# A change to a kernel

A Trainium2 kernel in raw Bass. Each change is traced through the code before it is run; then its result is given, and at the end why.

## The inputs

From the reference program:

~~~python
D_MODEL = 1024
BATCH = 1
SEQ = 1024
DEPTH = 2
DEC_BATCH = 8
DEC_SEQ = 1
PAST_LEN = 1024
PAGE_SIZE = 128
S5_WIDTH = D_MODEL // 2
S5_GROUP = 16
S5_GROUPS = S5_WIDTH // S5_GROUP
S5_STATE = 64
MLSTM_WIDTH = D_MODEL - S5_WIDTH
MLSTM_HEAD_DIM = 128
MLSTM_HEADS = MLSTM_WIDTH // MLSTM_HEAD_DIM
MLSTM_CHUNK = 64
ATT_HEAD_DIM = 128
ATT_HEADS = D_MODEL // ATT_HEAD_DIM
ATT_KV_HEADS = 2
ATT_GROUP = ATT_HEADS // ATT_KV_HEADS
ATT_WIDTH = ATT_HEADS * ATT_HEAD_DIM
IDX_HEADS = 8
IDX_DIM = 64
TOPK_MAX = 256
Q_BLOCK = 128
D_FF = 4 * D_MODEL
EPS = 1e-6
IN0_SIZES = (S5_WIDTH, MLSTM_WIDTH, MLSTM_WIDTH, MLSTM_WIDTH, MLSTM_WIDTH, MLSTM_HEADS, MLSTM_HEADS)
IN1_SIZES = (ATT_WIDTH, ATT_KV_HEADS * ATT_HEAD_DIM, ATT_KV_HEADS * ATT_HEAD_DIM, IDX_HEADS * IDX_DIM, IDX_DIM, IDX_HEADS)
IN0_WIDTH = sum(IN0_SIZES)
IN1_WIDTH = sum(IN1_SIZES)
kernel_name = "hybrid_s5_mlstm_dsa_decoder_step"
~~~

The reference program's inputs, by name, type and shape:

~~~text
x_prompt: float32 [1, 1024, 1024]
x_sample: float32 [8, 1, 1024]
state_s5_re: float32 [8, 32, 64]
state_s5_im: float32 [8, 32, 64]
state_mlstm_c: float32 [8, 4, 128, 128]
state_mlstm_n: float32 [8, 4, 128]
state_mlstm_m: float32 [8, 4]
cache_k: float32 [80, 128, 2, 128]
cache_v: float32 [80, 128, 2, 128]
cache_kidx: float32 [80, 128, 64]
page_table: int32 [8, 8]
norm_mix: float32 [2, 1024]
norm_mlp: float32 [2, 1024]
norm_final: float32 [1024]
w_in0: float32 [1024, 2568]
s5_lam_re: float32 [32, 64]
s5_lam_im: float32 [32, 64]
s5_log_dt: float32 [32]
s5_b_re: float32 [32, 64, 16]
s5_b_im: float32 [32, 64, 16]
s5_c_re: float32 [32, 16, 64]
s5_c_im: float32 [32, 16, 64]
s5_d: float32 [512]
w_glu: float32 [512, 512]
b_glu: float32 [512]
b_igate: float32 [4]
b_fgate: float32 [4]
w_out0: float32 [1024, 1024]
w_in1: float32 [1024, 2120]
w_out1: float32 [1024, 1024]
w_up: float32 [2, 1024, 4096]
w_down: float32 [2, 4096, 1024]
~~~

## The kernel

This version passes the check below. Parts that the changes do not touch are left out, as marked.

~~~python
import math
from contextlib import ExitStack
import concourse.bass as bass
import concourse.mybir as mybir
F32 = mybir.dt.float32
F32R = mybir.dt.float32r
I32 = mybir.dt.int32
ALU = mybir.AluOpType
ACT = mybir.ActivationFunctionType
AX_X = mybir.AxisListType.X
P = 128
D = 1024
KT = D // P
T = 1024
B = 8
N = T + B
CHUNKS = 3
CH = N // CHUNKS
TB = T // P
FF_GROUPS = 4
EPS = 1e-6
S5_W = 512
G = 32
GC = 16
GS = 64
SC = 8
NC = T // SC
YW = NC + 1 + B
UW = YW + B
BW = UW + 1
QUAD = 4
MH = 4
DH = 128
MC = 128
# ... lines 35 to 39 left out
IDIM = 64
# ... lines 41 to 48 left out
        self.sem = ctx.enter_context(nc.semaphore(name))
        self.stage = stage
        self.counts = []
    def at(self, n):
        return n + sum(count for stage, count in self.counts if stage < self.stage.now)
    def passed(self, n):
        self.counts.append((self.stage.now, n))
# ... lines 56 to 58 left out
class Tiles:
    pass
# ... lines 61 to 78 left out
class Machine:
    def __init__(self, ctx, nc, ins, outs):
        self.nc, self.ctx = nc, ctx
# ... lines 82 to 88 stand in the diff
        self.layer = 0
        self.resid = sb("resid", [P, KT, N])
        self.inv_rms = sb("inv_rms", [P, N])
# ... lines 92 to 102 left out
        self.s5_d, self.b_glu, self.g_final = self.vecs[:, 32:36], self.vecs[:, 36:40], self.vecs[:, 40:48]
# ... lines 104 to 106 left out
        self.ps = [self.ps_pair[b // 2][:, (b % 2) * 512:(b % 2) * 512 + 512] for b in range(8)]
        def signal(name):
            return Signal(ctx, nc, name, self.stage)
# ... lines 110 to 112 left out
        self.set_free = signal("set_free")
# ... lines 114 to 124 left out
        self.stored = signal("stored")
# ... lines 126 to 129 left out
        self.pe_a = signal("pe_a")
# ... lines 131 to 134 left out
        self.act_a = signal("act_a")
        self.act_b = signal("act_b")
        self.act_c = signal("act_c")
        self.act_d = signal("act_d")
# ... lines 139 to 150 left out
        self.dve_a = signal("dve_a")
        self.dve_b = signal("dve_b")
        self.dve_c = signal("dve_c")
        self.dve_d = signal("dve_d")
        self.dve_e = signal("dve_e")
# ... lines 156 to 166 left out
        self.ring_out = [signal("ring_out0"), signal("ring_out1")]
# ... lines 168 to 172 left out
        self.k_out = signal("k_out")
        self.mt_in = signal("mt_in")
        self.scanned = signal("scanned")
        self.turned_back = signal("turned_back")
        self.s0_placed = signal("s0_placed")
        self.o_gated = signal("o_gated")
# ... lines 179 to 193 stand in the diff
    parts = []
    for stage in stages:
        m.stage.now += 1
        m.part = Part(m.stage.now)
        stage(m)
        m.part.tiles = m.placed()
        parts.append(m.part)
    m.part = None
    def run(engine, name):
        for part in parts:
            m.stage.now = part.number
            m.place(part.tiles)
            if name in part.programs:
                part.programs[name](engine)
    with m.nc.Block() as block:
        @block.sync
        def _(sp):
            run(sp, "sync")
        @block.gpsimd
        def _(pool):
            run(pool, "gpsimd")
        @block.tensor
        def _(pe):
            run(pe, "tensor")
        @block.scalar
        def _(act):
            run(act, "scalar")
        @block.vector
        def _(dve):
            run(dve, "vector")
def place_wide(m, name="proj", rows=20):
    m.proj = m.tile(m.right, name, [P, rows, N], side="right")
def place_in(m, layer):
# ... lines 227 to 230 left out
    if layer == 0:
        m.gates = m.tile(m.right, "gates", [36, 1, N], side="right")
# ... lines 233 to 235 left out
        place_wide(m, rows=IN1_ROWS)
# ... lines 237 to 240 left out
    m.last_hi = m.tile(m.left, "in_last_hi", [P, KT, m.last_width])
    m.last_lo = m.tile(m.left, "in_last_lo", [P, KT, m.last_width])
    if layer == 0:
        m.last_raw = m.tile(m.left, "in_last_raw", [P, KT, m.last_width])
        m.ring = [m.tile(m.left, f"in_ring{slot}_", [P, N]) for slot in range(2)]
        m.s5_work = m.tile(m.left, "s5_work", [P, 1, 16660])
        return
    m.last_raw = m.keys[:, 0, 2 * N:2 * N + KT * m.last_width].rearrange("p (k n) -> p k n", k=KT)
    m.sq = [m.keys[:, 0, N * i:N * i + N] for i in range(2)]
# ... lines 250 to 260 stand in the diff
    m.hidden = m.tile(m.left, "hidden", [P, KT, N])
def place_out(m):
    m.left.close()
# ... lines 264 to 267 left out
    m.x_hi = m.tile(m.left, "out_x_hi", [P, KT, N])
    m.x_lo = m.tile(m.left, "out_x_lo", [P, KT, N])
    m.relu = m.sq = [m.tile(m.left, f"relu_{slot}_", [P, N])[:] for slot in range(2)]
# ... lines 271 to 273 left out
def token_cols(n):
    return slice(n * CH, (n + 1) * CH)
def phase_load_x(m):
# ... lines 277 to 283 left out
    with nc.Block() as block:
# ... lines 285 to 304 left out
        def _(pe):
            pe.wait_ge(m.consts_set.sem, m.consts_set.at(1))
            for t in range(TB):
# ... lines 308 to 312 left out
                last.then_inc(m.pe_a.sem, 1)
# ... lines 314 to 319 left out
        def _(act):
# ... lines 321 to 328 left out
            act.wait_ge(m.dve_b.sem, m.dve_b.at(1))
# ... lines 330 to 335 left out
        def _(dve):
            V = nc.vector
            V.memset(m.inv_rms[:, 0:1], 0.0).then_inc(m.set_free.sem, 2)
            V.memset(m.inv_rms[:, 1:2], 0.0).then_inc(m.unit_done.sem, 2)
            V.memset(m.inv_rms[:, 2:3], 0.0).then_inc(m.w_split.sem, 2)
            V.memset(ssq, 1.0).then_inc(m.dve_b.sem, 1)
            for t in range(TB):
                dve.wait_ge(m.pe_a.sem, m.pe_a.at(t + 1))
# ... lines 344 to 380 left out
        last = m.nc.gpsimd.tensor_tensor(parts(lo[:, k]), x[:, k], hi[:, k], ALU.subtract)
# ... lines 382 to 388 left out
def unit_matmuls(pe, m, slot, j, x_hi, x_lo, ready=None):
# ... lines 390 to 395 left out
        last = product_parts(m.nc, banks, m.w_hi[:, slot, k, :], m.w_lo[:, slot, k, :], x_hi[:, k], x_lo[:, k],
                             k == 0, k == KT - 1)
# ... lines 398 to 405 left out
def low_tile(dve, m, x_hi, x_lo, gain, k, before=0):
# ... lines 407 to 409 left out
def square_tile(act, m, k, before=0):
# ... lines 411 to 413 left out
def add_square(dve, m, k, before=0):
# ... lines 415 to 429 left out
def last_tile_dve(dve, m, gain):
# ... lines 431 to 434 left out
        ins = m.nc.vector.tensor_scalar(m.inv_rms[:, token_cols(c)], m.ps[6 + c % 2][:, 0:CH], 1.0 / D, EPS, ALU.mult, ALU.add)
# ... lines 436 to 438 left out
    m.nc.vector.reciprocal(m.inv_rms[:], m.inv_rms[:]).then_inc(m.mean_set.sem, 1)
# ... lines 440 to 461 left out
def tile_final(eng, m, u):
    eng.wait_ge(m.set_free.sem, m.set_free.at(u + 3))
class Carver:
    def __init__(self, tile):
        self.flat = tile.rearrange("p a n -> p (a n)")
        self.at = 0
    def take(self, *shape, parts=P):
        n = math.prod(shape)
        ap = self.flat[0:parts, self.at:self.at + n]
        self.at += n
        assert self.at <= self.flat.shape[1], self.at
        names = "abcd"[:len(shape)]
        spec = " ".join(names)
        return ap if len(shape) == 1 else ap.rearrange(f"p ({spec}) -> p {spec}", **dict(zip(names[1:], shape[1:])))
def s5_tiles(m):
# ... lines 477 to 484 left out
    at = a.at
# ... lines 486 to 497 left out
    early = Carver(m.s5_work[:, :, at:])
    s.e = early.take(G, P)
    early = Carver(m.s5_work[:, :, at:])
# ... lines 501 to 503 left out
    early = Carver(m.s5_work[:, :, at_table:])
# ... lines 505 to 522 left out
def side_schedule():
    at = {}
# ... lines 525 to 532 left out
    for b, slot in enumerate(((11, 6), (12, 1), (12, 6), (13, 3), (15, 5), (16, 0), (16, 4), (17, 1))):
        put(*slot, "swap_in", b)
    for b, slot in enumerate(((12, 3), (13, 0), (13, 5), (14, 0), (16, 2), (16, 7), (17, 4), (17, 7))):
        put(*slot, "swap_out", b)
    for i, slot in enumerate(((14, 4), (14, 6), (15, 0), (15, 1), (15, 2), (17, 2), (17, 5), (17, 6), (18, 1), (18, 4),
                              (18, 6))):
        put(*slot, "y", i)
    put(19, 0, "fin", 0)
    put(3, 5, "c", 0)
    put(3, 7, "c", 1)
    order = [("lam", 0), ("s0", 0)]
# ... lines 544 to 549 stand in the diff
    w_out = m.ins["w_out0"].rearrange("(k p) n -> p k n", p=P)
    place_in(m, 0)
    s = s5_tiles(m)
    wg = m.last_raw[:]
    units = 20
    side_at, side_order, side_no = side_schedule()
    tri = triples()
    TWO_PI = 2 * math.pi
# ... lines 558 to 561 left out
    fin = s.spare[:, 0:3 * P]
# ... lines 563 to 567 left out
    def done(eng, *task):
        eng.wait_ge(m.side_done.sem, m.side_done.at(side_no[task] + 1))
# ... lines 570 to 573 left out
        eng.wait_ge(f.sem, f.at(n // 2 + 1))
    def both_freed(eng, *task):
        freed(eng, side_no[task])
# ... lines 577 to 583 stand in the diff
            nc.gpsimd.memset(s.u[:, :, NC:UW], 0.0).then_inc(m.u_clear.sem, 1)
            nc.gpsimd.memset(s.swap, 0.0)
            nc.gpsimd.memset(s.zeros, 0.0)
# ... lines 587 to 595 left out
            for u in range(1, units + 1):
                if u == 2:
                    pool.wait_ge(m.dma_d.sem, m.dma_d.at(32))
                    split(pool, m, wg, m.last_hi[:], m.last_lo[:]).then_inc(m.pool_a.sem, 1)
# ... lines 600 to 606 left out
        def _(sp):
            def load(u):
                load_unit(sp, m, u % 2, u // 2, w_in[:, :, u * P:u * P + P])
            def store(u):
                if u < 16:
                    sp.wait_ge(m.set_free.sem, m.set_free.at(u + 3))
# ... lines 613 to 615 left out
                sp.dma_start(dst, m.ring[u % 2][:]).then_inc(m.ring_out[u % 2].sem, 16)
            for half in (top, bot):
                sp.dma_start(s.lam_rows[:, 0, half], m.ins["s5_lam_re"]).then_inc(m.dma_a.sem, 16)
                sp.dma_start(s.lam_rows[:, 1, half], m.ins["s5_lam_im"]).then_inc(m.dma_a.sem, 16)
# ... lines 620 to 627 left out
            for part, name in enumerate(("re", "im")):
                for half in (top, bot):
                    sp.dma_start(s.b_in[half, part], m.ins["s5_b_" + name].rearrange("g s c -> s g c")
                                 ).then_inc(m.dma_e.sem, 16)
            sp.dma_start(m.spill, m.resid[:]).then_inc(m.x_stored.sem, 16)
# ... lines 633 to 636 left out
            load(2)
            load(3)
            for u in range(units):
# ... lines 640 to 645 stand in the diff
                sp.wait_ge(m.ring_out[slot].sem, m.ring_out[slot].at(16 * units // 2))
        @block.tensor
        def _(pe):
# ... lines 649 to 681 left out
            def k(half):
                begin("k", half)
                pe.wait_ge(m.e_set.sem, m.e_set.at(G // QUAD))
# ... lines 685 to 706 left out
            def y(i):
                begin("y", i)
                if i == 0:
                    pe.wait_ge(m.mt_in.sem, m.mt_in.at(16 * SC))
                    pe.wait_ge(m.s0_placed.sem, m.s0_placed.at(1))
                pe.wait_ge(m.turned_back.sem, m.turned_back.at((tri[i][1] - 1) // QUAD + 1))
# ... lines 713 to 717 left out
            def final(_):
                begin("fin", 0)
                pe.wait_ge(m.turned_back.sem, m.turned_back.at(G // QUAD))
# ... lines 721 to 745 left out
            pe.wait_ge(m.set_free.sem, m.set_free.at(units + 1))
# ... lines 747 to 749 left out
            last.then_inc(m.pe_a.sem, 1)
        @block.scalar
        def _(act):
# ... lines 753 to 757 left out
            nc.scalar.activation(s.dt, s.dt, ACT.Exp).then_inc(m.act_a.sem, 1)
            act.wait_ge(m.dve_b.sem, m.dve_b.at(1))
            nc.scalar.activation(s.tmp[:, 0, :], s.tmp[:, 0, :], ACT.Exp).then_inc(m.act_b.sem, 1)
# ... lines 761 to 763 left out
            y_channel = m.y_dram.rearrange("(g c) n -> c g n", c=GC)
            def load_u():
                act.wait_ge(m.ring_out[0].sem, m.ring_out[0].at(32))
                act.wait_ge(m.ring_out[1].sem, m.ring_out[1].at(32))
                act.wait_ge(m.u_clear.sem, m.u_clear.at(1))
                for step in range(SC):
                    rows = slice(P - GC * step - GC, P - GC * step)
                    act.dma_start(s.u[rows, :, 0:NC], by_channel[:, :, NC * step:NC * step + NC]).then_inc(m.u_in.sem, 16)
                act.dma_start(s.u[P - GC:P, :, NC + 1:YW], by_channel[:, :, T:N]).then_inc(m.u_in.sem, 16)
                act.dma_start(s.u[0:GC, :, YW:UW], by_channel[:, :, T:N]).then_inc(m.u_in.sem, 16)
# ... lines 774 to 776 left out
            def k(half):
                done(act, "k", half)
                nc.scalar.copy(s.kall[:, half * (G // 2):(half + 1) * (G // 2)].rearrange("p g c -> p (g c)"),
                               bank("k", half)[:, 0:G // 2 * GC]).then_inc(free("k", half), 1)
# ... lines 781 to 787 left out
            def m1(i):
# ... lines 789 to 792 left out
                if g1 == G:
                    act.wait_ge(m.k_out.sem, m.k_out.at(16 * (SC + 1)))
                    for j in range(SC):
                        act.dma_start(s.mt[GC * j:GC * j + GC], m.k_dram[:, :, GC * j:GC * j + P]).then_inc(m.mt_in.sem, 16)
            def y(i):
                done(act, "y", i)
                g0, g1 = tri[i]
                nc.scalar.copy(s.u[:, g0:g1, 0:YW], bank("y", i)[:, 0:YW * (g1 - g0)].rearrange("p (g n) -> p g n", n=YW)
                               ).then_inc(free("y", i), 1)
                for half in range(2):
                    g = slice(half * (G // 2), (half + 1) * (G // 2))
                    if g0 < g.stop <= g1:
                        both_freed(act, "y", i)
                        for step in range(SC):
                            act.dma_start(y_channel[:, g, NC * step:NC * step + NC], s.u[GC * step:GC * step + GC, g, 0:NC]
                                          ).then_inc(m.y_out.sem, 16)
                        act.dma_start(y_channel[:, g, T:N], s.u[0:GC, g, NC + 1:YW]).then_inc(m.y_out.sem, 16)
            def final(_):
                done(act, "fin", 0)
                out = bank("fin", 0)
                nc.scalar.copy(fin[0:G, 0:P], out[0:G, 0:P])
                nc.scalar.copy(fin[:, P:3 * P], out[:, P:3 * P]).then_inc(m.fin_set.sem, 1)
                act.wait_ge(m.fin_set.sem, m.fin_set.at(1))
                for part, name in enumerate(("re", "im")):
                    act.dma_start(m.outs["p_s5_" + name].rearrange("b g s -> (b g) s"), fin[0:G, GS * part:GS * part + GS]
                                  ).then_inc(m.stored.sem, 16)
                    act.dma_start(m.outs["s_s5_" + name].rearrange("(a b) g s -> (b g) a s", a=2),
                                  fin[:, P:3 * P].rearrange("p (a n) -> p a n", a=2)[:, :, GS * part:GS * part + GS]
                                  ).then_inc(m.stored.sem, 16)
            def gate(u):
                act.wait_ge(m.set_free.sem, m.set_free.at(u + 3))
                nc.scalar.activation(m.ring[u % 2][:], m.ring[u % 2][:], ACT.Sigmoid).then_inc(m.o_gated.sem, 1)
            kinds = {"et": et, "k": k, "m1": m1, "y": y, "fin": final}
            load_u()
            for u in range(2, units):
                for step in range(KT):
# ... lines 829 to 836 stand in the diff
        def _(dve):
            V = nc.vector
            V.tensor_scalar(root, ssq, 1.0 / D, EPS, ALU.mult, ALU.add)
            V.drain()
            V.reciprocal(root, root).then_inc(m.mean_set.sem, 1)
# ... lines 842 to 848 left out
            V.tensor_copy(m.inv_rms[:, 0:512], m.ps[6][:])
            V.tensor_copy(m.inv_rms[:, 512:T], m.ps[7][:]).then_inc(m.evac_a.sem, 1)
            dve.wait_ge(m.mean_part.sem, m.mean_part.at(2))
            V.tensor_copy(m.inv_rms[:, T:N], m.ps[6][:, 0:B]).then_inc(m.evac_a.sem, 1)
            V.drain()
            def evac(u):
                dve.wait_ge(m.unit_done.sem, m.unit_done.at(u + 1))
                if u >= 2:
                    dve.wait_ge(m.ring_out[u % 2].sem, m.ring_out[u % 2].at(16 * (u // 2)))
                out = m.ring[u % 2]
                for c in range(CHUNKS):
                    src, r, dst = m.ps[3 * (u % 2) + c][:, 0:CH], m.inv_rms[:, token_cols(c)], out[:, token_cols(c)]
                    if u < 4:
                        w = CH // SC if c < 2 else NC - 2 * (CH // SC)
                        c0 = c * (CH // SC)
                        if c == 2:
                            V.tensor_tensor(out[:, T:N], src[:, SC * w:CH], r[:, SC * w:CH], ALU.mult)
                        dst = out[:, 0:T].rearrange("p (s c) -> p c s", s=SC)[:, c0:c0 + w, :]
                        src, r = (t[:, 0:SC * w].rearrange("p (c s) -> p c s", s=SC) for t in (src, r))
                    last = V.tensor_tensor(dst, src, r, ALU.mult)
                last.then_inc(m.set_free.sem, 1)
# ... lines 870 to 881 left out
            def angles():
# ... lines 883 to 885 left out
                dve.wait_ge(m.act_a.sem, m.act_a.at(1))
                V.tensor_tensor(s.tmp[:, 0, :], s.lam[:, 0, :], s.dt, ALU.mult).then_inc(m.dve_b.sem, 1)
# ... lines 888 to 903 left out
            def powers():
                dve.wait_ge(m.act_b.sem, m.act_b.at(1))
# ... lines 906 to 963 left out
            def samples():
                done(dve, "s0", 0)
                rows = bank("s0", 0).rearrange("p (t b g) -> p t b g", t=2, b=B)
# ... lines 967 to 1008 left out
            def c_first():
                done(dve, "c", 0)
                done(dve, "c", 1)
                rows = [bank("c", part).rearrange("p (g c) -> p g c", g=G) for part in range(2)]
# ... lines 1013 to 1018 left out
            def c_quad(i):
                rows = [bank("c", part).rearrange("p (g c) -> p g c", g=G)[:, quad(i)] for part in range(2)]
# ... lines 1021 to 1074 left out
            def rotate_back(b):
# ... lines 1076 to 1082 left out
                V.tensor_tensor(x, x, t, ALU.add).then_inc(m.turned_back.sem, 1)
# ... lines 1084 to 1127 left out
            evac(14)
            table_level(1, 6)
            rotate(4)
            evac(15)
            rotate(5)
            rotate_back(4)
            rotate(6)
            rotate_back(5)
            evac(16)
# ... lines 1137 to 1149 stand in the diff
    m.dma_b.passed(64)
    m.dma_c.passed(48)
    m.dma_d.passed(32)
    m.dma_e.passed(64)
    m.x_stored.passed(16)
    m.stored.passed(64)
    m.o_gated.passed(4)
    m.u_in.passed(16 * 10)
    m.k_out.passed(16 * (SC + 1))
    m.mt_in.passed(16 * SC)
    m.y_out.passed(16 * 2 * (SC + 1))
    for q in (m.e_set, m.scanned, m.turned_back):
        q.passed(G // QUAD)
    m.side_done.passed(len(side_order))
    for slot, q in enumerate(m.side_free):
        q.passed(len([n for n in range(len(side_order) - 1) if n % 2 == slot]))
    for q in m.ring_out:
        q.passed(16 * units // 2)
# ... lines 1168 to 1173 left out
    units_passed(m, units)
def ml_tiles(m):
    s = m.ml = Tiles()
    a = Carver(m.ml_rows[:])
# ... lines 1178 to 1183 left out
    s.m0 = a.take(B, parts=MH)
    s.m_s = a.take(B, parts=MH)
    s.rows_s = a.take(3, B, parts=MH)
# ... lines 1187 to 1193 stand in the diff
    s.probs = [c.take(MH, MC) for _ in range(2)]
    s.q_part = [c.take(MH, MC) for _ in range(2)]
    s.h_tok = [c.take(MH, DH) for _ in range(2)]
# ... lines 1197 to 1199 left out
    s.pack = m.s5_small[:, 0, 0:T]
    x = Carver(m.s5_small[:])
# ... lines 1202 to 1213 left out
    s.tail = x.take(16, B)
    return s
def phase_ml_front(m):
# ... lines 1217 to 1238 stand in the diff
            with nc.allow_non_contiguous_dma("32 bytes a row"):
                sp.dma_start(s.tail, m.ml_dram[:, :, T:N]).then_inc(m.stored.sem, 16)
            sp.wait_ge(m.dve_d.sem, m.dve_d.at(1))
            with nc.allow_non_contiguous_dma("36 values"):
                sp.dma_start(m.outs["p_m"].rearrange("b h -> h b"), s.mx[:, T - 1:T]).then_inc(m.stored.sem, 16)
                sp.dma_start(m.outs["s_m"].rearrange("b h -> h b"), s.m_s).then_inc(m.stored.sem, 16)
# ... lines 1245 to 1250 stand in the diff
            pool.drain()
            nc.gpsimd.memset(s.mask[:, 0:T:MC], 0.0)
            nc.gpsimd.affine_select(out=s.sel, in_=s.sel, compare_op=ALU.not_equal, fill=1.0, base=0,
# ... lines 1254 to 1282 stand in the diff
                    last = nc.scalar.activation(gated[:, o, token_cols(c)], m.ps[3 * (o % 2) + c][:, 0:CH], ACT.Sigmoid,
                                                bias=m.b_glu[:, o:o + 1], scale=0.5)
                last.then_inc(m.act_d.sem, 1)
# ... lines 1286 to 1290 left out
            nc.scalar.activation(s.pack[96:100], s.mx[:, 0:T], ACT.Exp, scale=-1.0)
            nc.scalar.activation(s.decay_row, s.decay_row, ACT.Exp)
            nc.scalar.activation(s.rows_s, s.rows_s, ACT.Exp).then_inc(m.act_c.sem, 1)
            gate(2)
            gate(3)
# ... lines 1296 to 1339 stand in the diff
            V.tensor_tensor_scan(s.mx[:, 0:T], s.lf[:, 0:T], s.ig[:, 0:T], 0.0, ALU.add, ALU.max)
            V.tensor_tensor(s.tmp[:, 0:B], s.lf[:, T:N], s.m0, ALU.add)
            dve.drain()
            V.tensor_tensor(s.m_s, s.tmp[:, 0:B], s.ig[:, T:N], ALU.max)
            V.memset(s.m_prev[:, 0:1], 0.0)
            V.tensor_copy(s.m_prev[:, 1:], s.mx[:, MC - 1:T - 1:MC])
            V.tensor_tensor(s.gap, s.b[:, MC - 1:T:MC], s.mx[:, MC - 1:T:MC], ALU.subtract)
# ... lines 1347 to 1370 left out
        @block.tensor
        def _(pe):
# ... lines 1373 to 1384 stand in the diff
                pe.wait_ge(m.act_d.sem, m.act_d.at(o - 1))
                for k in range(4):
                    rows(o, k)
            pe.wait_ge(m.act_c.sem, m.act_c.at(3))
            for c in range(NMC):
                nc.tensor.matmul(m.ps[6][:, 16 * c:16 * c + 16], s.pack[:, c * MC:(c + 1) * MC], quarter, start=True, stop=True)
            for h in range(MH):
# ... lines 1392 to 1394 left out
                at = 2 * MH * NMC + 3 * B * h
                last = nc.tensor.matmul(m.ps[7][:, at:at + 3 * B], s.sel[:, h],
# ... lines 1397 to 1407 stand in the diff
    for q in (m.pool_a, m.pool_b, m.dve_d, m.pe_b):
        q.passed(1)
def phase_ml_chunks(m):
    nc = m.nc
    s = m.ml
    scale = DH ** -0.5
    ps_a, ps_s, ps_v, ps_k = m.ps[0], m.ps[1], m.ps[2], m.ps[3]
    W = DH + 1
# ... lines 1416 to 1419 left out
    loads = m.stage_in
# ... lines 1421 to 1425 left out
    with nc.Block() as block:
        @block.sync
        def _(sp):
            def stage(c):
                sp.dma_start(s.stage[c % 4], m.ml_dram[:, :, c * MC:(c + 1) * MC]).then_inc(loads[c % 4].sem, 16)
# ... lines 1431 to 1435 left out
            sp.dma_start(m.outs["s_n"].rearrange("b h k -> (b h) k"), s.n_rows[0:B * MH, 1]).then_inc(m.stored.sem, 16)
            for c in range(NMC):
                sp.wait_ge(m.dve_d.sem, m.dve_d.at(c + 1))
                sp.dma_start(m.outs["s_c"][c].rearrange("h k v -> k h v"), s.c_smp[c]).then_inc(m.state_out.sem, 16)
                if c + 4 < NMC:
                    sp.wait_ge(m.dve_e.sem, m.dve_e.at(c + 1))
                    stage(c + 4)
            sp.wait_ge(m.dve_b.sem, m.dve_b.at(NMC))
            sp.dma_start(m.outs["p_c"].rearrange("b h k v -> k (b h) v"), s.c_state[NMC % 2][:, :, 0:DH]
                         ).then_inc(m.stored.sem, 16)
            sp.wait_ge(m.act_e.sem, m.act_e.at(2))
            sp.dma_start(m.outs["p_n"].rearrange("b h k -> (b h) k"), s.n_rows[0:MH, 0]).then_inc(m.stored.sem, 16)
            sp.wait_ge(m.state_out.sem, m.state_out.at(16 * B))
            sp.wait_ge(m.stored.sem, m.stored.at(48))
        @block.tensor
        def _(pe):
            def inputs(c):
                load = loads[c % 4]
                x = s.stage[c % 4]
                pe.wait_ge(load.sem, load.at(16 * (c // 4 + 1)))
                if c >= 1:
                    pe.wait_ge(m.act_d.sem, m.act_d.at(c))
                for h in range(MH):
                    last = nc.tensor.matmul(heads(ps_a)[:, h], s.sel[:, h], s.a[:, c * MC:(c + 1) * MC], start=True, stop=True)
                last.then_inc(m.pe_a.sem, 1)
                if c >= 1:
                    pe.wait_ge(m.dve_a.sem, m.dve_a.at(c))
# ... lines 1463 to 1467 left out
                if c >= 3:
                    pe.wait_ge(m.dve_e.sem, m.dve_e.at(c - 2))
# ... lines 1470 to 1500 left out
            def gains(c):
                pe.wait_ge(m.act_b.sem, m.act_b.at(c + 1))
                pe.wait_ge(m.act_c.sem, m.act_c.at(c + 1))
                if c >= 1:
                    pe.wait_ge(m.dve_b.sem, m.dve_b.at(c))
# ... lines 1506 to 1509 left out
            def numbers(c):
                pe.wait_ge(m.dve_a.sem, m.dve_a.at(c + 1))
# ... lines 1512 to 1514 left out
                if c >= 1:
                    pe.wait_ge(m.pool_b.sem, m.pool_b.at(c))
                    pe.wait_ge(m.dve_b.sem, m.dve_b.at(c))
# ... lines 1518 to 1676 left out
    for load in loads:
# ... lines 1678 to 1755 left out
        last = nc.vector.tensor_tensor(x, m.ps[3 * slot + c][:, 0:CH], x, ALU.add)
    last.then_inc(m.set_free.sem, 1)
def phase_mlp(m, layer):
# ... lines 1759 to 1763 left out
    units = FF_GROUPS * per_group
# ... lines 1765 to 1885 left out
def phase_final(m):
# ... lines 1887 to 1893 left out
    early = 3
    def rows(t):
# ... lines 1896 to 1967 left out
Q_UNITS, KV_UNITS, QI_UNITS = 8, 4, 4
def score_width(i):
    return P * (i + 1)
def l1_tiles(m):
# ... lines 1972 to 1976 left out
    at = 2 * N + KT * (IDIM + IH)
    late = Carver(m.keys[:, :, 0:at])
    early = Carver(m.keys[:, :, at:])
# ... lines 1980 to 1995 left out
    s.after = x.take(TB)
# ... lines 1997 to 2004 left out
    s.before = x.take(B, PAGES, parts=SB)
# ... lines 2006 to 2022 left out
def phase_in1(m):
    nc = m.nc
    w_in = m.ins["w_in1"].rearrange("(k p) n -> p k n", p=P)
    units = QI_UNITS
# ... lines 2027 to 2090 left out
def phase_rows(m):
# ... lines 2092 to 2095 left out
    W = IDIM + IH
    half = TB // 2
    with nc.Block() as block:
# ... lines 2099 to 2107 left out
        def _(dve):
# ... lines 2109 to 2112 left out
            for i in range(2):
                dve.wait_ge(m.pe_a.sem, m.pe_a.at(i + 1))
                rows = m.ps[i][:, 0:half * W].rearrange("p (t w) -> p t w", w=W)
# ... lines 2116 to 2152 left out
def phase_index(m):
# ... lines 2154 to 2163 left out
    with nc.Block() as block:
# ... lines 2165 to 2172 left out
        def _(pe):
            def prompt(n):
# ... lines 2175 to 2177 left out
                half, w = h % 2, score_width(i)
                rows = slice(IDIM * half, IDIM * half + IDIM)
# ... lines 2180 to 2302 left out
def phase_topk(m):
# ... lines 2304 to 2331 left out
    units = Q_UNITS + KV_UNITS
# ... lines 2333 to 2345 left out
        at = 3 * (u % 2) if u < Q_UNITS else 0
# ... lines 2347 to 2352 left out
    with nc.Block() as block:
        @block.sync
        def _(sp):
            def load(u):
# ... lines 2357 to 2392 left out
        def _(pe):
# ... lines 2394 to 2424 left out
            def rows(t):
# ... lines 2426 to 2658 left out
def phase_attend(m):
    nc = m.nc
    s = m.l1
    scale = DH ** -0.5
# ... lines 2663 to 2688 left out
    with nc.Block() as block:
# ... lines 2690 to 2705 left out
        def _(pe):
# ... lines 2707 to 2720 left out
            def turn_probs(n):
# ... lines 2722 to 2726 left out
                half = dve_blocks(i)
# ... lines 2728 to 2780 left out
        def _(dve):
            V = nc.vector
            def mask(n):
# ... lines 2784 to 2792 left out
                V.tensor_scalar(st[:, a + 1:a + 2], st[:, a:a + 1], -scale, None, ALU.mult).then_inc(m.dve_a.sem, 1)
            def copy_t(n):
                i, h = heads[n]
                half = dve_blocks(i)
# ... lines 2797 to 2801 left out
                ins.then_inc(m.dve_b.sem, 1)
# ... lines 2803 to 2820 left out
            def sample_part(n):
# ... lines 2822 to 2828 left out
                if n == add_at:
                    dve.wait_ge(m.act_d.sem, m.act_d.at(1))
# ... lines 2831 to 2856 left out
        def _(act):
            def exps(n):
# ... lines 2859 to 2861 left out
                act.wait_ge(m.dve_a.sem, m.dve_a.at(n + 1))
                nc.scalar.activation(masked[n % 2][:, 0:w], masked[n % 2][:, 0:w], ACT.Exp, bias=st[:, a + 1:a + 2],
                                     scale=scale, accum_out=st[:, a + 2:a + 3]).then_inc(m.act_a.sem, 1)
            def copy_t(n):
                i, h = heads[n]
                half = dve_blocks(i)
# ... lines 2868 to 2870 left out
                nc.scalar.copy(probs_t[n % 2][:, half:i + 1].rearrange("p a n -> p (a n)"), by_act[:, 0:(i + 1 - half) * P]
                               ).then_inc(m.act_b.sem, 1)
            def out(n):
                i, h = heads[n]
                act.wait_ge(m.pe_d.sem, m.pe_d.at(n + 1))
                nc.scalar.copy(m.normed[:, h, i * P:(i + 1) * P], ps_ot[:, 0:P]).then_inc(m.act_c.sem, 1)
            exps(0)
            exps(1)
            for n in range(n_heads + 2):
# ... lines 2880 to 2885 left out
                if n == exp_at:
                    act.wait_ge(m.dve_d.sem, m.dve_d.at(3))
                    nc.scalar.activation(flat4, flat4, ACT.Exp, scale=scale)
                    nc.scalar.activation(flat3(s.new_p), flat3(s.new_p), ACT.Exp, scale=scale).then_inc(m.act_d.sem, 1)
    for q in (m.pe_a, m.pe_b, m.pe_c, m.pe_d, m.act_a, m.act_b, m.act_c, m.dve_a, m.dve_b, m.dve_c):
# ... lines 2891 to 2893 left out
    m.act_d.passed(1)
    for q in m.page_in:
        q.passed(16 * PAGES)
# ... lines 2897 to 2903 stand in the diff
def program(nc, ins, outs):
    with ExitStack() as ctx:
        m = Machine(ctx, nc, ins, outs)
        m.spill = nc.dram_tensor("resid_spill", [P, KT, N], F32).ap()
        m.s5_dram = nc.dram_tensor("s5_by_channel", [S5_W, N], F32).ap()
        m.y_dram = nc.dram_tensor("s5_outputs", [S5_W, N], F32).ap()
        m.ml_dram = nc.dram_tensor("ml_inputs", [P, 16, N], F32).ap()
        m.q_dram = nc.dram_tensor("query_rows", [P, AH, N], F32).ap()
        m.k_dram = nc.dram_tensor("s5_kernels", [GC, G, (2 * SC - 1) * GC], F32).ap()
        for phase in PHASES:
# ... lines 2914 to 2932 left out
    arrays, ins, outs = {}, {}, {}
# ... lines 2934 to 2936 left out
        ins[name] = nc.dram_tensor(f"in_{name}", a.shape, _mybir.dt.from_np(a.dtype), kind="ExternalInput").ap()
# ... lines 2938 to 2942 left out
~~~

## The check

Each version is built for the chip and then run in the instruction-level simulator with its race detector on. The run must end, and the outputs must be finite and agree with the reference within bounds. A version can fail by a data race, a semaphore race, a deadlock, NaN or inf, wrong values, a read of memory that it has not written, or a refusal by the build. The simulator fills memory that was never written with NaN and refuses most reads of bytes that still belong to an earlier tile. The race detector takes semaphore waits and drains, with what follows from them, as order. Queue order serves between TensorE's matmuls and transposes, except in the row-tile case below; on another engine it does not order a compute instruction's write after an earlier compute instruction's read, whatever the distance. It also counts as data races, when nothing orders them, two engines on one PSUM bank and 32-partition quadrant, reads included; two matmuls from different row tiles of one tiling mode into one bank and quadrant; and two Pool instructions in which different Q7 cores both read or both write the same 16 partitions, the cores being counted from each operand's start partition. A wait on an engine's compute instruction covers its earlier compute instructions. Most reads of SBUF or PSUM bytes last written under another tensor's name are refused, padding included.

## Change 1, to the kernel above

~~~diff
--- before.py
+++ after.py
@@ -82,7 +82,7 @@
         self.ins, self.outs = ins, outs
         self.stage = Stage()
         self.part = None
-        self.place((None,) * 12)
+        self.place((None,) * 13)
         def sb(name, shape, dt=F32):
             return ctx.enter_context(nc.sbuf_tensor(name, shape, dt))
         self.left, self.mixed, self.ahead, self.right = ExitStack(), ExitStack(), ExitStack(), ExitStack()
@@ -179,15 +179,23 @@
         self.y_out = signal("y_out")
         self.fin_set = signal("fin_set")
         self.gained = signal("gained")
+        self.glu_in = [signal(f"glu_in{k}") for k in range(4)]
+        self.glu_w_in = signal("glu_w_in")
+        self.gates_in = signal("gates_in")
+        self.skipped = signal("skipped")
+        self.squared = signal("squared")
+        self.cubed = signal("cubed")
+        self.tanh_done = signal("tanh_done")
+        self.gelu_done = signal("gelu_done")
         self.page_in = [signal(f"page_in{b}") for b in range(B)]
     def block(self):
         return self.part if self.part else self.nc.Block()
     def placed(self):
         return (self.x_hi, self.x_lo, self.h_hi, self.h_lo, self.next_hi, self.next_lo, self.relu, self.sq,
-                self.last_hi, self.last_lo, self.last_raw, self.proj)
+                self.last_hi, self.last_lo, self.last_raw, self.proj, self.ring)
     def place(self, tiles):
         (self.x_hi, self.x_lo, self.h_hi, self.h_lo, self.next_hi, self.next_lo, self.relu, self.sq,
-         self.last_hi, self.last_lo, self.last_raw, self.proj) = tiles
+         self.last_hi, self.last_lo, self.last_raw, self.proj, self.ring) = tiles
     def tile(self, stack, name, shape, side="left"):
         return stack.enter_context(self.nc.sbuf_tensor(f"{name}{self.layer}", shape, F32, side=side))
 def joined(m, *stages):
@@ -250,11 +258,21 @@
 def place_mixer(m):
     m.left.close()
     m.normed = m.tile(m.mixed, "normed", [P, KT, N])
-    m.hidden = m.tile(m.left, "hidden", [P, KT, N])
-    m.wts = m.tile(m.left, "wts", [P, 2, KT, P])
-    m.ml_rows = m.tile(m.left, "ml_rows", [P, 1, 7900])
     m.ml_ahead = m.tile(m.left, "ml_ahead", [P, 1, 2 * 16 * MC])
-    m.s5_small = m.tile(m.left, "s5_small", [P, 1, 2720])
+    m.s5_small = m.tile(m.left, "s5_small", [P, 1, KT * N - 2 * 16 * MC])
+    m.ml_rows = m.tile(m.left, "ml_rows", [P, 1, 7928])
+    m.ml_work = m.tile(m.left, "ml_work", [P, 1, 10488])
+    g = m.glu = Tiles()
+    c = Carver(m.ml_work[:])
+    late = c.take(4, N)
+    c.take(184)
+    early = c.take(4, N)
+    g.y = [early[:, 0], early[:, 1], late[:, 0], late[:, 1]]
+    g.u = [early[:, 2], early[:, 3], late[:, 2], late[:, 3]]
+    g.w = c.take(4, 4 * P)
+    x = Carver(m.resid[:])
+    g.inner = x.take(4, N)
+    g.gated = x.take(4, N)
 def place_attend(m):
     m.ahead.close()
     m.normed = m.tile(m.mixed, "normed", [P, KT, N])
@@ -544,6 +562,29 @@
     for slot in sorted(at):
         order += at[slot]
     return at, order, {task: n for n, task in enumerate(order)}
+GELU_CUBIC = 0.044715
+def gelu_load(sp, m, k):
+    sp.dma_start(m.glu.y[k], m.y_dram[k * P:(k + 1) * P]).then_inc(m.glu_in[k].sem, 16)
+    sp.dma_start(m.glu.u[k], m.s5_dram[k * P:(k + 1) * P]).then_inc(m.glu_in[k].sem, 16)
+def gelu_square(act, m, k):
+    act.wait_ge(m.skipped.sem, m.skipped.at(k + 1))
+    m.nc.scalar.activation(m.glu.inner[:, k], m.glu.y[k], ACT.Square).then_inc(m.squared.sem, 1)
+def gelu_tanh(act, m, k):
+    act.wait_ge(m.cubed.sem, m.cubed.at(k + 1))
+    m.nc.scalar.activation(m.glu.inner[:, k], m.glu.inner[:, k], ACT.Tanh, scale=GELU_CUBIC * math.sqrt(2 / math.pi)
+                           ).then_inc(m.tanh_done.sem, 1)
+def gelu_skip(dve, m, k):
+    y = m.glu.y[k]
+    dve.wait_ge(m.glu_in[k].sem, m.glu_in[k].at(32))
+    m.nc.vector.scalar_tensor_tensor(y, m.glu.u[k], m.s5_d[:, k:k + 1], y, ALU.mult, ALU.add).then_inc(m.skipped.sem, 1)
+def gelu_cube(dve, m, k):
+    inner = m.glu.inner[:, k]
+    dve.wait_ge(m.squared.sem, m.squared.at(k + 1))
+    m.nc.vector.scalar_tensor_tensor(inner, inner, 1.0 / GELU_CUBIC, m.glu.y[k], ALU.add, ALU.mult).then_inc(m.cubed.sem, 1)
+def gelu_end(dve, m, k):
+    dve.wait_ge(m.tanh_done.sem, m.tanh_done.at(k + 1))
+    m.nc.vector.scalar_tensor_tensor(m.glu.y[k], m.glu.inner[:, k], 1.0, m.glu.y[k], ALU.add, ALU.mult
+                                     ).then_inc(m.gelu_done.sem, 1)
 def phase_in0(m):
     nc = m.nc
     w_in = m.ins["w_in0"].rearrange("(k p) n -> p k n", p=P)
@@ -577,7 +618,7 @@
         freed(eng, side_no[task] - 1)
     def quad(b):
         return slice(QUAD * b, QUAD * b + QUAD)
-    with nc.Block() as block:
+    with m.block() as block:
         @block.gpsimd
         def _(pool):
             nc.gpsimd.memset(wg, 0.0).then_inc(m.pool_a.sem, 1)
@@ -640,6 +681,17 @@
                 store(u)
                 if u + 4 < units:
                     load(u + 4)
+                if u == 17:
+                    sp.wait_ge(m.y_out.sem, m.y_out.at(16 * (SC + 1)))
+                    sp.wait_ge(m.turned_back.sem, m.turned_back.at(G // QUAD))
+                    gelu_load(sp, m, 0)
+                    gelu_load(sp, m, 1)
+                if u == 18:
+                    sp.wait_ge(m.y_out.sem, m.y_out.at(16 * 2 * (SC + 1)))
+                    done(sp, "fin", 0)
+                    gelu_load(sp, m, 2)
+                    gelu_load(sp, m, 3)
+                    sp.dma_start(m.glu.w, m.ins["w_glu"].rearrange("(k p) n -> p k n", p=P)).then_inc(m.glu_w_in.sem, 16)
             for slot in range(2):
                 load_unit(sp, m, slot, units // 2, w_out[:, :, slot * P:slot * P + P])
             for slot in range(2):
@@ -829,8 +881,18 @@
                     for kind, i in side_at.get((u, step), ()):
                         if kind in kinds:
                             kinds[kind](i)
+                if u == 19:
+                    for k in range(2):
+                        gelu_tanh(act, m, k)
+                    for k in range(2, 4):
+                        gelu_square(act, m, k)
                 if u >= 16:
                     gate(u)
+                if u == 18:
+                    for k in range(2):
+                        gelu_square(act, m, k)
+            for k in range(2, 4):
+                gelu_tanh(act, m, k)
             act.wait_ge(m.y_out.sem, m.y_out.at(16 * 2 * (SC + 1)))
             act.wait_ge(m.stored.sem, m.stored.at(64))
         @block.vector
@@ -1137,13 +1199,34 @@
             rotate(7)
             rotate_back(6)
             rotate_back(7)
-            for u in range(17, units):
-                evac(u)
+            evac(17)
+            for k in range(2):
+                gelu_skip(dve, m, k)
+            evac(18)
+            for k in range(2):
+                gelu_cube(dve, m, k)
+            for k in range(2):
+                gelu_end(dve, m, k)
+            for k in range(2, 4):
+                gelu_skip(dve, m, k)
+            evac(19)
+            for k in range(2, 4):
+                gelu_cube(dve, m, k)
+            for k in range(2, 4):
+                gelu_end(dve, m, k)
             dve.wait_ge(m.pe_a.sem, m.pe_a.at(1))
             for c in range(CHUNKS):
                 for rows in (slice(0, 4), slice(32, 36)):
-                    V.tensor_tensor(m.gates[rows, 0, token_cols(c)], m.ps[c][rows, 0:CH], m.inv_rms[rows, token_cols(c)], ALU.mult)
+                    last = V.tensor_tensor(m.gates[rows, 0, token_cols(c)], m.ps[c][rows, 0:CH], m.inv_rms[rows, token_cols(c)],
+                                           ALU.mult)
+            last.then_inc(m.gates_in.sem, 1)
     m.pool_a.passed(2)
+    for q in (m.skipped, m.squared, m.cubed, m.tanh_done, m.gelu_done):
+        q.passed(4)
+    for q in m.glu_in:
+        q.passed(32)
+    m.glu_w_in.passed(16)
+    m.gates_in.passed(1)
     for q in (m.pe_a, m.pool_b, m.u_clear, m.s0_placed, m.act_a, m.act_b, m.act_c, m.dve_b, m.dve_c, m.fin_set):
         q.passed(1)
     m.dma_a.passed(80)
@@ -1187,7 +1270,7 @@
     c, e = Carver(m.resid[:]), Carver(m.ml_ahead[:])
     s.stage = [t.take(16, MC) for t in (e, e, c, c)]
     s.c_smp = [c.take(MH, DH) for _ in range(B)]
-    c = Carver(m.hidden[:])
+    c = Carver(m.ml_work[:])
     s.c_state = [c.take(MH, DH + 1) for _ in range(2)]
     s.v_ext = [c.take(MH, DH + 1) for _ in range(2)]
     s.k_tok = [c.take(MH, DH) for _ in range(2)]
@@ -1217,22 +1300,12 @@
     nc = m.nc
     place_mixer(m)
     s = ml_tiles(m)
-    w_glu = m.wts[:].rearrange("p a b c -> p (a b c)").rearrange("p (k n) -> p k n", k=4)
-    y = m.normed[:, 4:8, :]
-    u = m.hidden[:, 0:4, :]
-    x = Carver(m.resid[:])
-    inner = x.take(4, N)
-    gated = x.take(4, N)
-    loads = (m.dma_c, m.dma_d, m.dma_e, m.dma_f)
-    cubic = 0.044715
+    w_glu, y, gated = m.glu.w, m.glu.y, m.glu.gated
     quarter = m.ident[:].rearrange("p (q x) -> p q x", x=32)[:, :, 0:MH]
-    with nc.Block() as block:
+    with m.block() as block:
         @block.sync
         def _(sp):
-            for k in range(4):
-                sp.dma_start(y[:, k], m.y_dram[k * P:(k + 1) * P]).then_inc(loads[k].sem, 16)
-                sp.dma_start(u[:, k], m.s5_dram[k * P:(k + 1) * P]).then_inc(loads[k].sem, 16)
-            sp.dma_start(w_glu, m.ins["w_glu"].rearrange("(k p) n -> p k n", p=P)).then_inc(m.dma_b.sem, 16)
+            sp.wait_ge(m.pe_a.sem, m.pe_a.at(0))
             for c in range(2):
                 sp.dma_start(s.stage[c], m.ml_dram[:, :, c * MC:(c + 1) * MC]).then_inc(m.stage_in[c].sem, 16)
             sp.dma_start(s.n_rows[0:B * MH, 0], m.ins["state_mlstm_n"].rearrange("b h k -> (b h) k")).then_inc(m.norms_in.sem, 16)
@@ -1245,6 +1318,10 @@
             sp.wait_ge(m.stored.sem, m.stored.at(48))
         @block.gpsimd
         def _(pool):
+            pool.wait_ge(m.pe_a.sem, m.pe_a.at(0))
+            pool.wait_ge(m.y_out.sem, m.y_out.at(0))
+            for slot in range(2):
+                pool.wait_ge(m.ring_out[slot].sem, m.ring_out[slot].at(0))
             nc.gpsimd.memset(s.sel, 0.0)
             nc.gpsimd.memset(s.pack, 0.0).then_inc(m.pool_b.sem, 1)
             nc.gpsimd.memset(s.mask[:, 0:T], 1.0)
@@ -1254,29 +1331,18 @@
                                     pattern=[[-1, MH], [0, P]], channel_multiplier=1).then_inc(m.pool_a.sem, 1)
         @block.scalar
         def _(act):
+            act.wait_ge(m.pe_a.sem, m.pe_a.at(0))
+            act.wait_ge(m.y_out.sem, m.y_out.at(0))
+            for slot in range(2):
+                act.wait_ge(m.ring_out[slot].sem, m.ring_out[slot].at(0))
             act.dma_start(s.bias[:, 0:1], m.ins["b_igate"].rearrange("(h a) -> h a", a=1)).then_inc(m.dma_a.sem, 16)
             act.dma_start(s.bias[:, 1:2], m.ins["b_fgate"].rearrange("(h a) -> h a", a=1)).then_inc(m.dma_a.sem, 16)
             with nc.allow_non_contiguous_dma("32 values"):
                 act.dma_start(s.m0, m.ins["state_mlstm_m"].rearrange("b h -> h b")).then_inc(m.dma_a.sem, 16)
-            def square(k):
-                act.wait_ge(m.dve_a.sem, m.dve_a.at(k + 1))
-                nc.scalar.activation(inner[:, k], y[:, k], ACT.Square).then_inc(m.act_a.sem, 1)
-            def tanh(k):
-                act.wait_ge(m.dve_b.sem, m.dve_b.at(k + 1))
-                nc.scalar.activation(inner[:, k], inner[:, k], ACT.Tanh, scale=cubic * math.sqrt(2 / math.pi)
-                                     ).then_inc(m.act_b.sem, 1)
-            square(0)
-            square(1)
             act.wait_ge(m.dve_c.sem, m.dve_c.at(1))
             nc.scalar.activation(s.tmp, s.tmp, ACT.Exp, scale=-1.0).then_inc(m.act_c.sem, 1)
             act.wait_ge(m.dve_c.sem, m.dve_c.at(2))
             nc.scalar.activation(s.tmp, s.tmp, ACT.Ln).then_inc(m.act_c.sem, 1)
-            tanh(0)
-            square(2)
-            tanh(1)
-            square(3)
-            tanh(2)
-            tanh(3)
             def gate(o):
                 act.wait_ge(m.pe_a.sem, m.pe_a.at(o + 1))
                 for c in range(CHUNKS):
@@ -1296,44 +1362,27 @@
         @block.vector
         def _(dve):
             V = nc.vector
-            def skip(k):
-                dve.wait_ge(loads[k].sem, loads[k].at(32))
-                V.scalar_tensor_tensor(y[:, k], u[:, k], m.s5_d[:, k:k + 1], y[:, k], ALU.mult, ALU.add).then_inc(m.dve_a.sem, 1)
-            def cube(k):
-                dve.wait_ge(m.act_a.sem, m.act_a.at(k + 1))
-                V.scalar_tensor_tensor(inner[:, k], inner[:, k], 1.0 / cubic, y[:, k], ALU.add, ALU.mult).then_inc(m.dve_b.sem, 1)
-            def gelu(k):
-                dve.wait_ge(m.act_b.sem, m.act_b.at(k + 1))
-                V.scalar_tensor_tensor(y[:, k], inner[:, k], 1.0, y[:, k], ALU.add, ALU.mult).then_inc(m.dve_e.sem, 1)
             def gate_out(k):
                 dve.wait_ge(m.act_d.sem, m.act_d.at(k + 1))
                 V.scalar_tensor_tensor(m.normed[:, k, 0:T].rearrange("p (c s) -> p s c", s=SC),
                                        gated[:, k, 0:T].rearrange("p (s c) -> p s c", s=SC), 0.5,
-                                       y[:, k, 0:T].rearrange("p (s c) -> p s c", s=SC), ALU.mult, ALU.mult)
-                V.scalar_tensor_tensor(m.normed[:, k, T:N], gated[:, k, T:N], 0.5, y[:, k, T:N], ALU.mult, ALU.mult)
-            skip(0)
-            skip(1)
+                                       y[k][:, 0:T].rearrange("p (s c) -> p s c", s=SC), ALU.mult, ALU.mult)
+                V.scalar_tensor_tensor(m.normed[:, k, T:N], gated[:, k, T:N], 0.5, y[k][:, T:N], ALU.mult, ALU.mult)
+            dve.wait_ge(m.y_out.sem, m.y_out.at(0))
+            for slot in range(2):
+                dve.wait_ge(m.ring_out[slot].sem, m.ring_out[slot].at(0))
             dve.wait_ge(m.dma_a.sem, m.dma_a.at(48))
+            dve.drain()
             V.tensor_scalar(s.ig, m.gates[0:4, 0], s.bias[:, 0:1], None, ALU.add)
             V.tensor_copy(s.b, m.gates[32:36, 0])
             dve.drain()
             V.tensor_scalar(s.lf, s.b, s.bias[:, 1:2], None, ALU.add)
             dve.drain()
             V.scalar_tensor_tensor(s.tmp, s.lf, -1.0, s.lf, ALU.mult, ALU.max).then_inc(m.dve_c.sem, 1)
-            cube(0)
             dve.wait_ge(m.act_c.sem, m.act_c.at(1))
             V.tensor_scalar(s.tmp, s.tmp, 1.0, None, ALU.add).then_inc(m.dve_c.sem, 1)
-            skip(2)
-            cube(1)
-            gelu(0)
-            skip(3)
-            cube(2)
-            gelu(1)
-            cube(3)
-            gelu(2)
             dve.wait_ge(m.act_c.sem, m.act_c.at(2))
             V.scalar_tensor_tensor(s.lf, s.lf, 0.0, s.tmp, ALU.min, ALU.subtract)
-            gelu(3)
             dve.drain()
             dve.wait_ge(m.pool_a.sem, m.pool_a.at(1))
             V.tensor_tensor_scan(s.b[:, 0:T], s.mask[:, 0:T], s.lf[:, 0:T], 0.0, ALU.mult, ALU.add)
@@ -1373,12 +1422,15 @@
             def rows(o, k):
                 for c in range(CHUNKS):
                     last = nc.tensor.matmul(m.ps[3 * (o % 2) + c][:, 0:CH], w_glu[:, k, o * P:(o + 1) * P],
-                                            y[:, k, token_cols(c)], start=(k == 0), stop=(k == 3))
+                                            y[k][:, token_cols(c)], start=(k == 0), stop=(k == 3))
                 if k == 3:
                     last.then_inc(m.pe_a.sem, 1)
-            pe.wait_ge(m.dma_b.sem, m.dma_b.at(16))
+            pe.wait_ge(m.glu_w_in.sem, m.glu_w_in.at(0))
+            pe.wait_ge(m.set_free.sem, m.set_free.at(2))
+            pe.wait_ge(m.gates_in.sem, m.gates_in.at(0))
             for k in range(4):
-                pe.wait_ge(m.dve_e.sem, m.dve_e.at(k + 1))
+                if k == 0:
+                    pe.wait_ge(m.gelu_done.sem, m.gelu_done.at(0))
                 for o in range(2):
                     rows(o, k)
             for o in range(2, 4):
@@ -1397,11 +1449,8 @@
                                         s.rows_s.rearrange("p q b -> p (q b)"), start=True, stop=True)
             last.then_inc(m.pe_b.sem, 1)
     m.dma_a.passed(48)
-    m.dma_b.passed(16)
     m.stored.passed(48)
-    for load in loads:
-        load.passed(32)
-    for q in (m.dve_a, m.dve_b, m.dve_e, m.act_a, m.act_b, m.act_d, m.pe_a):
+    for q in (m.act_d, m.pe_a):
         q.passed(4)
     for q in (m.dve_c, m.act_c):
         q.passed(3)
@@ -2897,7 +2946,7 @@
     m.dma_a.passed(16)
     m.dma_b.passed(16)
     m.stored.passed(6 * 16)
-PHASES = [phase_load_x, phase_in0, phase_ml_front, phase_ml_chunks,
+PHASES = [phase_load_x, lambda m: joined(m, phase_in0, phase_ml_front), phase_ml_chunks,
           lambda m: joined(m, lambda m: phase_out(m, "w_out0", 0), lambda m: phase_mlp(m, 0), phase_in1),
           phase_rows, phase_index, phase_topk, phase_attend,
           lambda m: joined(m, lambda m: phase_out(m, "w_out1", 1), lambda m: phase_mlp(m, 1), phase_final)]
~~~

### Trace

1. Hunks in order.
 - `place` and `placed` carry 13 tiles, adding `m.ring`.
 - New signals: `glu_in[0..3]`, `glu_w_in`, `gates_in`, `skipped`, `squared`, `cubed`, `tanh_done`, `gelu_done`.
 - `place_mixer`: order `normed`, `ml_ahead` 4096 words, `s5_small` KT*N-4096 = 4160, `ml_rows` 7928, `ml_work` 10488. `g.y`, `g.u`, `g.w` lie in `ml_work`; `inner` and `gated` lie in `resid`.
 - Six helpers for load, square, tanh, skip, cube and end.
 - `phase_in0`: uses `m.block()`; SP issues GELU loads at u == 17 and u == 18; ScalarE and VectorE carry the GELU steps; `gates_in` follows the gates; new `passed` counts.
 - `ml_tiles`: the carver moves from `hidden` to `ml_work`.
 - `phase_ml_front`: loads and GELU removed; entry waits with `.at(0)` on SP, Pool, ScalarE and VectorE; PE reads `y[k]`.
 - `PHASES` joins `phase_in0` with `phase_ml_front`.

2. Are the names bound when used? `joined` traces both stages, then runs the programs. `m.glu` is assigned in `place_mixer` during the second trace, and the helpers read `m.glu` only inside the programs. `m.ring` would otherwise be whatever a later stage left, and `m.place(part.tiles)` restores it. Bound.

3. Sizes of the new tile. `late` = 4*1032 = 4128, gap 184, `early` 4128, `w` 2048: 4128+184+4128+2048 = 10488, exactly `ml_work`. In `resid`, `inner` and `gated` take 2*4128 = 8256 = KT*N. `ml_ahead` and `s5_small` together make 8256. The carvers fit. How `early` and `late` lie over `s5_work` depends on `s5_tiles`, mostly left out, so nothing is concluded from that.

4. Can the new waits deadlock? SP at u == 17 has done `store(17)`, so ScalarE's `gate(17)` is past. It waits for `y_out` 144 and all of `turned_back`; `rotate_back(7)` stands before `evac(17)` on VectorE. VectorE then does `evac(17)`, `gelu_skip` 0 and 1 (fed by those loads), and `evac(18)`. ScalarE at u = 18 runs its side tasks, `gate(18)` (needs `evac(18)`), then squares 0 and 1 (need `skipped`). VectorE's cubes 0 and 1 follow. SP at u == 18 needs `y_out` 288, issued by ScalarE at slot (18, 6), and task `fin` at (19, 0); PE's unit 19 goes to banks 3 to 5, freed by `evac(17)`. ScalarE at u = 19 does tanh 0 and 1, then squares 2 and 3, fed by `gelu_skip` 2 and 3 before `evac(19)`. Nothing printed closes a cycle.

5. Is `sp.wait_ge(m.y_out.sem, m.y_out.at(16 * (SC + 1)))` met by one set of increments? SC = 8, so the threshold is 144, while the phase total is `m.y_out.passed(16 * 2 * (SC + 1))` = 288. ScalarE's `y(i)` issues 8 step DMAs plus one sample DMA per half, all with `.then_inc(m.y_out.sem, 16)`. With 11 triples over 32 groups, the last being short, half 0 goes out where `g0 < 16 <= g1`: triple 5 (groups 15 to 17), slot (17, 2). Half 1 goes out at triple 10, slot (18, 6). Both halves raise the one semaphore.

6. Does anything hold half 1's DMAs back until half 0 has landed, or until SP has passed its wait? Between the two issues ScalarE performs:
 - `done(act, "y", i)` for triples 6 to 10, which wait for PE side matmuls;
 - `both_freed(act, "y", i)`, which waits for PSUM copies being freed, not for a DMA;
 - `gate(17)`: `set_free.at(20)`, that is `evac(17)`.
 `evac(17)` waits for `unit_done.at(18)` and `ring_out[1].at(16 * 8)`, that is earlier stores. The `gelu_skip` calls, which do depend on SP's wait, come after `evac(17)` on VectorE, and `gate(18)`, which would inherit them, comes after slot (18, 6) on ScalarE.

7. Could PE supply the missing order? The side matmul at (18, 6) sits in unit 18, whose banks 0 to 2 are freed by `evac(16)`. Its weights come from SP's `load(u + 4)` at u = 14, before the new wait. The y tasks wait on `turned_back`, finished by `rotate_back(7)` before `evac(17)`. `begin` is left out; the printed `freed` uses PSUM-copy signals, and the tasks just ahead of triple 10 are y copies made by ScalarE itself. No printed line brings SP's wait or half 0's completion back to ScalarE before slot (18, 6).

8. Would the shared issue queue close it? Both halves come from the ScalarE queue. The Trainium skill's DMA page says completion is not FIFO per issuing engine, and that with two DMAs in flight on one semaphore the later one's early engine completions can fill the count of the earlier. So 144 may be made of, say, 143 counts of half 0 and one of half 1. The wait at 144 is one that different increments can meet. `y_dram[0:128]` and `[128:256]` would then be read with a share of half 0 possibly still unwritten, so the DRAM ordering also falls.

9. For comparison, `act.wait_ge(m.ring_out[0].sem, m.ring_out[0].at(32))` is partial too, but store 4 waits for `evac(4)`, which itself waits for `ring_out[0].at(16 * 2)`. Third increments cannot arrive before the first two have landed. The `y_out` wait has no such partner. Each `glu_in[k]` carries exactly two DMAs and is waited at 32, the full count; these close.

10. The second `y_out` wait, 288, is the full total, so only one set of increments meets it.

11. Is `resid` free for `inner`? `gelu_square` writes it while `m.spill` was read from it much earlier with `x_stored`. The wait for `x_stored` is not among the printed lines (633 to 636 are left out), so this stays undecided. The same holds for `s.spare`, the source of the `fin` stores.

12. Entry waits of the second stage. `m.pe_a.at(0)` includes in0's one; `set_free.at(2)` adds the two initial counts to the units passed, so it means `evac(19)`; `gates_in.at(0)` covers VectorE's reads of banks 0 to 2 before PE overwrites them; `gelu_done.at(0)` means all four y rows. The removed `dve_e` waits are replaced by `gelu_done.at(0)`, and the removed `loads` waits by those on `glu_in[k]` in the first stage. On VectorE, `dve.drain()` precedes the read of `m.gates`, so that read-after-write is ordered.

13. GELU arithmetic: y = u*d + y, square, (y² + 1/c)*y, tanh scaled by c*sqrt(2/pi), (t+1)*y; the 0.5 stays in `gate_out`. Values are unchanged.

14. Weighing: steps 5 to 8 give a wait of 144 on a semaphore whose 288 counts come from two unordered groups. The ambiguity exists on every schedule, because no edge holds back the second group, even if timing usually lets half 0 land first. The stale read of `y_dram` is a consequence and would count as a data race if named first. The forecast is a semaphore race on `y_out` at SP's u == 17 wait.

Verdict before the run: it fails with a semaphore race (chance of passing: 22 in 100).

### Result

The version failed with a semaphore race.

~~~text
SemaphoreRace: Activation (I-2738) increments semaphore 174:y_out from 144 to 160 and is not ordered after SP (I-353)'s wait for it >= 144, which can be met by Activation (I-2715) (incremented it to 16), Activation (I-2716) (incremented it to 32), Activation (I-2717) (incremented it to 48), Activation (I-2718) (incremented it to 64), Activation (I-2719) (incremented it to 80), Activation (I-2720) (incremented it to 96), Activation (I-2721) (incremented it to 112), Activation (I-2722) (incremented it to 128), Activation (I-2723) (incremented it to 144) and also by Activation (I-2716) (incremented it to 32), Activation (I-2717) (incremented it to 48), Activation (I-2718) (incremented it to 64), Activation (I-2719) (incremented it to 80), Activation (I-2720) (incremented it to 96), Activation (I-2721) (incremented it to 112), Activation (I-2722) (incremented it to 128), Activation (I-2723) 
~~~

## Trying a fix

Steps 5 to 8 found this: I-2738, the first of half 1, can feed SP's wait for 144, meant for half 0's I-2715 to I-2723. ScalarE must await 144 first. Printed twin: SP's `s.tail` load raises `stored` unordered with ScalarE's `stored.at(64)` wait; entry waits mend it.

~~~diff
--- before.py
+++ after.py
@@ -856,4 +856,6 @@
                     if g0 < g.stop <= g1:
                         both_freed(act, "y", i)
+                        if half == 1:
+                            act.wait_ge(m.y_out.sem, m.y_out.at(16 * (SC + 1)))
                         for step in range(SC):
                             act.dma_start(y_channel[:, g, NC * step:NC * step + NC], s.u[GC * step:GC * step + GC, g, 0:NC]
@@ -1307,4 +1309,5 @@
         def _(sp):
             sp.wait_ge(m.pe_a.sem, m.pe_a.at(0))
+            sp.wait_ge(m.stored.sem, m.stored.at(0))
             for c in range(2):
                 sp.dma_start(s.stage[c], m.ml_dram[:, :, c * MC:(c + 1) * MC]).then_inc(m.stage_in[c].sem, 16)
@@ -1320,4 +1323,5 @@
         def _(pool):
             pool.wait_ge(m.pe_a.sem, m.pe_a.at(0))
+            pool.wait_ge(m.stored.sem, m.stored.at(0))
             pool.wait_ge(m.y_out.sem, m.y_out.at(0))
             for slot in range(2):
~~~

Half 1's increments now follow all nine counted by SP's 144, so only half 0 meets it. The `stored` waits put the second stage's increments after the four `fin` stores, and order Pool after the reads of their source, whose place rests on left-out lines. No counts or space change, and half 0's DMAs need nothing later, so no deadlock follows. The left-out reuse of `resid` and `s5_work` remains the main risk. Chance of passing: 77 in 100.

The patched version passed the check.

The run confirms that the patched version passes; it was not run on a chip. ScalarE's wait for 144 cures the fault with more order than needed: half 1's DMAs can no longer overlap half 0's. "ScalarE must await 144 first" is false, since a semaphore per half would also do. The `stored` hunks were not tested alone. For the count alone, SP's could stand just before the `s.tail` load; whether the loads before it land on the source of the `fin` stores rests on left-out lines. Pool's guesses at the left-out place of `fin`, and Pool raises no `stored`.

## Why change 1 failed

The message gives the rule: a wait for part of a count must not be one that different increments can meet. Before the change, the printed `y_out` wait was for the full total, and phases in separate blocks did not share `stored` across a join.

A chip could be harmed: two DMAs in flight on one semaphore can let a wait pass early, so `y_dram` could be read stale. This is not run, and half 1 is issued later, so it may be rare.

The trace in hindsight. The forecast was right, and steps 5 to 8 decided it.

Step 5's triple bounds rest on `triples()`, left out, though the eleven `y` slots are printed. Step 4's gating of `store(17)` and step 12's reading of `set_free.at(2)` rest on left-out lines, the latter on the body of `units_passed`. Step 7 leaned on an unseen `begin`; the message settles that no order came from there.

Step 11's doubt over `resid` and `s.spare` was not settled line by line. The patched version does not move those buffers, and it passed, but its added `stored` waits may also order Pool and SP after the reads of `s.spare`. The stale `y_dram` read of steps 8 and 14 is gone there.

The trace did not weigh ScalarE's wait for 64 of `stored`, a semaphore that the joined second stage raises too. The message does not report it, and no run tested it alone.

To carry over. When a change adds a wait for part of a semaphore's total, or joins stages so that a wait for one stage's total becomes such a wait, check that every later increment is ordered after that wait or after the increments it counts. If nothing orders it, give each group of DMAs its own semaphore and wait for that group's full count, or make the issuing engine wait for the first group before it issues the second, which gives up their overlap.
